# A change to a kernel

A Trainium2 kernel in raw Bass. Each change is traced through the code before it is run; then its result is given, and at the end why.

## The inputs

From the reference program:

~~~python
D_MODEL = 1024
BATCH = 1
SEQ = 256
DEPTH = 1
N_MIXERS = 2
RMS_EPS = 1e-5
SSD_EXPAND = 2
SSD_D_INNER = SSD_EXPAND * D_MODEL
SSD_HEADDIM = 64
SSD_N_HEADS = SSD_D_INNER // SSD_HEADDIM
SSD_N_GROUPS = 4
SSD_HEADS_PER_GROUP = SSD_N_HEADS // SSD_N_GROUPS
SSD_D_STATE = 128
SSD_D_CONV = 4
SSD_CHUNK = 128
SSD_GN = SSD_N_GROUPS * SSD_D_STATE
SSD_CONV_DIM = SSD_D_INNER + 2 * SSD_GN
SSD_IN_DIM = SSD_D_INNER + SSD_CONV_DIM + SSD_N_HEADS
DA_HEAD_DIM = 64
DA_N_HEADS = D_MODEL // (2 * DA_HEAD_DIM)
DA_Q_BLOCK = 128
MEM_LEN = 256
XA_N_HEADS = 4
XA_HEAD_DIM = D_MODEL // XA_N_HEADS
N_EXPERTS = 32
TOP_K = 4
D_FF = D_MODEL
SWIGLU_LIMIT = 7.0
SWIGLU_ALPHA = 1.702
MOE_BLOCK = 256
N_SSD_LAYERS = (DEPTH + N_MIXERS - 1) // N_MIXERS
N_DA_LAYERS = DEPTH // N_MIXERS
kernel_name = 'hybrid_ssd_diffattn_memxattn_moe'
~~~

The reference program's inputs, by name, type and shape:

~~~text
x: float32 [1, 256, 1024]
mem: float32 [1, 256, 1024]
mixer_norm: float32 [1, 1024]
xattn_norm: float32 [1, 1024]
mem_norm: float32 [1, 1024]
ffn_norm: float32 [1, 1024]
ssd_w_in: float32 [1, 1024, 5152]
ssd_conv_w: float32 [1, 4, 3072]
ssd_conv_b: float32 [1, 3072]
ssd_dt_bias: float32 [1, 32]
ssd_a_log: float32 [1, 32]
ssd_d: float32 [1, 32]
ssd_norm: float32 [1, 2048]
ssd_w_out: float32 [1, 2048, 1024]
da_w_qkv: float32 [0, 1024, 3072]
da_lambda_q1: float32 [0, 64]
da_lambda_k1: float32 [0, 64]
da_lambda_q2: float32 [0, 64]
da_lambda_k2: float32 [0, 64]
da_subln: float32 [0, 128]
da_w_o: float32 [0, 1024, 1024]
xa_w_q: float32 [1, 1024, 1024]
xa_w_kv: float32 [1, 1024, 2048]
xa_w_o: float32 [1, 1024, 1024]
moe_w_router: float32 [1, 1024, 32]
moe_b_router: float32 [1, 32]
moe_w_gate_up: float32 [1, 32, 1024, 2048]
moe_b_gate_up: float32 [1, 32, 2048]
moe_w_down: float32 [1, 32, 1024, 1024]
moe_b_down: float32 [1, 32, 1024]
final_norm: float32 [1024]
~~~

## The kernel

This version passes the check below. Parts that the changes do not touch are left out, as marked.

~~~python
from contextlib import ExitStack
import concourse.bass as bass
from concourse import mybir
F32 = mybir.dt.float32
F32R = mybir.dt.float32r
I32 = mybir.dt.int32
U32 = mybir.dt.uint32
ALU = mybir.AluOpType
ACT = mybir.ActivationFunctionType
AX_X = mybir.AxisListType.X
ds = bass.ds
P = 128
SEQ = 256
TC = SEQ // P
D = 1024
KD = D // P
DI = 2048
HEADS, HD, GROUPS, HPG = 32, 64, 4, 8
GW_ = DI // GROUPS
NCONV = 3072 // P
XH, XHD = 4, 256
NE, TOPK = 32, 4
SLOTS = 64
CHUNKS = SEQ // SLOTS
# ... lines 25 to 31 left out
WP = 4096
EP = 2048
# ... lines 34 to 36 left out
def build(nc, x, mem, mixer_norm, xattn_norm, mem_norm, ffn_norm, w_in, conv_w, conv_b, dt_bias, a_log,
          d_skip, ssd_norm, w_out, xa_w_q, xa_w_kv, xa_w_o, w_router, b_router, w_gate_up, b_gate_up,
          w_down, b_down, final_norm, out):
    with ExitStack() as ctx:
        def sb(name, shape, dt=F32):
            return ctx.enter_context(nc.sbuf_tensor(name, shape, dt))
        def sem(name):
            return ctx.enter_context(nc.semaphore(name))
# ... lines 45 to 51 left out
        sq, sq_at = big("sq", 2048)
        def part(base, first, end, r=None, **sizes):
            v = base[:, first:end]
            return v.rearrange(r, **sizes) if r else v
# ... lines 56 to 62 left out
        xr = part(mid, 6144, 8192, r="p (k s) -> p k s", k=KD)
# ... lines 64 to 84 left out
        rows_a = part(ring, 20480, 20608)
        rows_b = part(ring, 20608, 20736)
        bg_rows = part(ring, 10240, 10752)
        xn0 = part(ring, 4096, 6144, r="p (t n) -> p t n", t=TC)
        states = part(sq, 0, 2048, r="p (g n) -> p g n", g=GROUPS)
        xn2 = part(sq, 0, 2048, r="p (t n) -> p t n", t=TC)
# ... lines 91 to 96 stand in the diff
        at = [3072]
        def late(n, r=None, **kw):
            v = wring[:, at[0]:at[0] + n]
            at[0] += n
            return v.rearrange(r, **kw) if r else v
        g_fin = late(D)
        xn = late(2048, "p (t n) -> p t n", t=TC)
        xs = part(wring, 0, 1024, r="p (j k s) -> p j k s", j=2, k=KD)
        act = part(wring, 1024, 1536, r="p (k s) -> p k s", k=KD)
        onehot = part(wring, 1536, 1792, r="p (j t s) -> p j t s", j=2, t=TC)
        scat = part(wring, 1792, 2048, r="p (t s) -> p t s", t=TC)
        scatT = part(wring, 2048, 2304)
        gus = late(1024)
        gu = late(1024, "p (a j h s) -> p a j h s", a=2, j=4, h=2)
        sg = late(512, "p (j h s) -> p j h s", j=4, h=2)
        ysb = late(512)
        bdn = late(1024)
        cst = sb("cst", [P, 4, P])
# ... lines 115 to 122 stand in the diff
        eps = sb("eps", [P, 1])
        warm = sb("warm", [P, 1])
        nrm = sb("nrm", [P, 6, 2])
        rst = sb("rst", [P, 6, 2])
        dtv = sb("dtv", [P, TC, HEADS])
        dta = sb("dta", [P, TC, HEADS])
        dtb_ = sb("dtb_", [P, TC, HEADS])
        acm = sb("acm", [P, TC, HEADS])
        dec = sb("dec", [P, 2, HEADS])
        aneg = sb("aneg", [P, HEADS])
        ssu = sb("ssu", [P, 8])
        rsu = sb("rsu", [P, 8])
        att = sb("att", [P, 3, 8])
# ... lines 136 to 148 stand in the diff
        pick = sb("pick", [P, 16])
        lst = sb("lst", [1, 48])
        lst_i = sb("lst_i", [1, 48], I32)
        ps = [ctx.enter_context(nc.psum_tensor(f"ps{b}", [P, 512], F32)) for b in range(8)]
        (ld_x, ld_mem, ld_rows, ld_small, ld_bg, ld_g, ld_bdn, ld_wdt, ld_wrt, cst_step, cst_done) = (
            sem(n) for n in ("ld_x", "ld_mem", "ld_rows", "ld_small", "ld_bg", "ld_g", "ld_bdn", "ld_wdt",
                             "ld_wrt", "cst_step", "cst_done"))
        w_ready = [sem(f"w_ready{s}") for s in range(3)]
        g_ready = [sem(f"g_ready{s}") for s in range(GP)]
        d_ready = [sem(f"d_ready{s}") for s in range(DP)]
        (par_ps, par_sb, std, normed, nt_ps, nt_dve, nt_act, dt_ps, dt_e, dt_s, da_ok, ac_ps,
         u_ps, conv_done, silu_done, z_ps, z_done, xs_ps, xs_done, bt_ps, bt_sb, dec_in, dec_ok) = (
            sem(n) for n in ("par_ps", "par_sb", "std", "normed", "nt_ps", "nt_dve",
# ... lines 162 to 164 left out
        (du_ok, prep_ps, diff_ok, cb_ok, exp_ok, mt_ok, main_ps, st_ok, xde_ok, y_read, u_ok, ssu_ok, kv_ps,
         kv_sb, stdu, un_ok, ut_ps, ut_hi, ut_lo, wo_ps, h_ok) = (
            sem(n) for n in ("du_ok", "prep_ps", "diff_ok", "cb_ok", "exp_ok", "mt_ok", "main_ps", "st_ok",
                             "xde_ok", "y_read", "u_ok", "ssu_ok", "kv_ps", "kv_sb", "stdu", "un_ok", "ut_ps",
                             "ut_hi", "ut_lo", "wo_ps", "h_ok"))
        (q_ps, q_sb, sc_ps, nmax, pexp, pn_ok, pT_ps, pT_sb, pv_ps, pv_sb) = (
            sem(n) for n in ("q_ps", "q_sb", "sc_ps", "nmax", "pexp", "pn_ok", "pT_ps", "pT_sb", "pv_ps",
                             "pv_sb"))
        (rt_ps, lmax, rexp, mask_ok, gate_ok, rank_ps, cnt_ps, val_ok, pos_ps, pick_ok, lst_ps, lst_ok) = (
            sem(n) for n in ("rt_ps", "lmax", "rexp", "mask_ok", "gate_ok", "rank_ps", "cnt_ps", "val_ok",
                             "pos_ps", "pick_ok", "lst_ps", "lst_ok"))
# ... lines 176 to 181 stand in the diff
                             "up_b", "sg_ok", "act_ok", "dn_used", "y_ok", "scat_ok", "st_ps", "sT_ok", "fin_ps",
                             "fsum", "stdf", "o_ok", "ld_out"))
        def cols(w, row0, c0):
            return w[row0:row0 + D, c0:c0 + 512].rearrange("(k p) n -> p k n", p=P)
        pieces = [cols(w_in, 0, DI + DI), cols(w_in, 0, DI + DI + 512)]
        pieces += [cols(w_in, 0, DI + 512 * n) for n in range(4)]
# ... lines 188 to 207 left out
        SPLIT = (2, 3, 4, 5, 6, 7, 8, 9, 13, 14, 15, 16, 18, 19, 20, 21)
# ... lines 209 to 211 left out
        HI_AT = (even, over_zs, even, over_zs) + (even, odd, even, odd) + 4 * late_
# ... lines 213 to 215 left out
        def w_parts(n, k):
            base, slot = HI_AT[SPLIT.index(n)][k // 4]
            c0 = EP * slot + 512 * (k % 4)
            return base[:, c0:c0 + 512], wlo[:, WP * (n % 3) + 512 * k:WP * (n % 3) + 512 * (k + 1)]
        def w_half(n, half):
            base, slot = HI_AT[SPLIT.index(n)][half]
            c0 = WP * (n % 3) + EP * half
# ... lines 223 to 233 left out
        def load_gate_up(sp, e, s):
            sp.dma_start(gu_w(s), gu_dram[e, s, :, :, :]).then_inc(g_ready[s], 16)
        def load_down(sp, e, s):
            sp.dma_start(dn_w(s), dn_dram[e, s, :, :, :]).then_inc(d_ready[s], 16)
        block = ctx.enter_context(nc.Block())
        @block.sync
# ... lines 240 to 249 stand in the diff
                sp.dma_start(small[:, n, :], v.partition_broadcast(P)).then_inc(ld_small, 16)
            sp.dma_start(b_rt[:, :], b_router.partition_broadcast(P)).then_inc(ld_small, 16)
            sp.dma_start(bg_rows, b_gate_up.rearrange("e (f q) -> (e f) q", q=512)).then_inc(ld_bg, 16)
# ... lines 253 to 260 stand in the diff
                sp.dma_start(wpiece(n), pieces[n]).then_inc(w_ready[n % 3], 16)
            sp.wait_ge(sc_ps, XH)
            sp.dma_start(g_ffn, ffn_norm.partition_broadcast(P)).then_inc(ld_g, 16)
            sp.wait_ge(pT_ps, XH)
            for s in range(GP):
                load_gate_up(sp, 0, s)
            sp.wait_ge(wo_ps, 10)
            for s in range(DP):
                load_down(sp, 0, s)
            sp.dma_start(bdn[0:NE, :], b_down).then_inc(ld_bdn, 16)
            sp.dma_start(g_fin, final_norm.partition_broadcast(P)).then_inc(ld_gf, 16)
            def reload_gate_up(e, i, c):
                for s in range(GP):
                    sp.wait_ge(gu_used, 2 * GP * i + (GP * (c - 1) + s + 1))
                    load_gate_up(sp, e, s)
            def reload_down(e, i, c):
                for s in range(DP):
                    sp.wait_ge(dn_used, 2 * DP * i + (DP * (c - 1) + s + 1))
# ... lines 279 to 285 left out
            sp.wait_ge(lst_ok, 1)
# ... lines 287 to 293 left out
            for t in range(TC):
                sp.wait_ge(o_ok, t + 1)
                sp.dma_start(out[P * t:P * (t + 1), :], h[:, t, :]).then_inc(ld_out, 16)
            sp.wait_ge(ld_out, 16 * TC)
        @block.gpsimd
        def _(pool):
            step = [0]
            def settle(ins):
                ins.then_inc(cst_step, 1)
                step[0] += 1
                pool.wait_ge(cst_step, step[0])
            nc.gpsimd.memset(eps[:, :], EPS)
            nc.gpsimd.memset(ident, 0.0)
            settle(nc.gpsimd.memset(cst[:, 1:4, :], 1.0))
            nc.gpsimd.affine_select(out=ident, in_=ident, compare_op=ALU.not_equal, fill=1.0, base=0,
                                    pattern=[[-1, P]], channel_multiplier=1)
            nc.gpsimd.affine_select(out=tri, in_=tri, compare_op=ALU.is_ge, fill=0.0, base=0,
# ... lines 311 to 317 stand in the diff
                settle(nc.gpsimd.iota(col_i[r, 1:2], pattern=[[0, 1]], base=0, channel_multiplier=1))
                least = SLOTS * chunk if chunk else 2 * SEQ
                settle(nc.gpsimd.iota(col_i[r, 2:3], pattern=[[0, 1]], base=least, channel_multiplier=0))
            nc.gpsimd.tensor_copy(iota[:, :], iota_i[:, :])
            nc.gpsimd.tensor_copy(col[:, :], col_i[:, :]).then_inc(cst_done, 1)
            pool.wait_ge(da_ok, 1)
            pool.wait_ge(z_ps, 8)
            for i in range(2 * GROUPS):
# ... lines 326 to 329 left out
                nc.gpsimd.tensor_tensor(du[:, i % 2, :, :], tri.unsqueeze(1).to_broadcast([P, HPG, P]),
                                        a.unsqueeze(2).to_broadcast([P, HPG, P]), ALU.mult).then_inc(du_ok, 1)
        @block.tensor
        def _(pe):
            mm, tr = nc.tensor.matmul, nc.tensor.transpose
            def take(n):
# ... lines 336 to 344 stand in the diff
                    for b in range(4):
                        for k in (2 * b, 2 * b + 1):
                            at_ = (k % 2) * SEQ + t * P
                            last = tr(ps[bank0 + b][:, at_:at_ + P], src[:, t, k * P:(k + 1) * P], ident)
                        if t == TC - 1:
                            last.then_inc(nt_ps, 1)
                    if t == 0 and filler:
                        filler(t)
            def await_nt(n):
                pe.wait_ge(nt_dve, 4 * n + 4)
                pe.wait_ge(nt_act, 4 * n + 4)
            norm_transposes(0, xn0)
            await_nt(0)
            def dt_and_biases():
# ... lines 359 to 367 left out
                last.then_inc(par_ps, 1)
            def project_T(n, banks, src, done, guard):
                w = take(n)
                for b in range(2):
                    guard(b)
                    for m in range(2):
                        for k in range(KD):
                            c0 = (2 * b + m) * P
# ... lines 376 to 389 left out
            def split_T(n, banks, x_hl, done, guard):
                for b in range(2):
                    guard(b)
                    for m in range(2):
                        for k in range(KD):
# ... lines 395 to 397 left out
                            c0, dst = (2 * b + m) * P, ps[banks[b]][:, SEQ * m:SEQ * (m + 1)]
# ... lines 399 to 415 left out
            for q in range(4):
# ... lines 417 to 426 left out
                if q == 0:
                    pe.wait_ge(par_sb, 2)
# ... lines 429 to 455 left out
            def keys_values(quarter):
                i, half = quarter // 2, quarter // 2 % 2
# ... lines 458 to 461 left out
                if i < 4:
                    m = quarter % 2
                    for k in range(KD):
                        c0 = (2 * half + m) * P
# ... lines 466 to 473 left out
            def scan(i):
# ... lines 475 to 478 left out
                for j in range(HPG):
                    c0 = GW_ * g + HD * j
                    last = mm(ps[5][:, HD * j:HD * (j + 1)], mt[:, i % 2, j, :], xd[:, c, c0:c0 + HD],
                              start=True, stop=True)
                if c == 0:
# ... lines 484 to 487 left out
                    mm(ps[6][:, :], btok[:, g, :], xde, start=True, stop=True).then_inc(main_ps, 1)
# ... lines 489 to 527 left out
            await_nt(2)
# ... lines 529 to 539 left out
            for hd in range(XH):
# ... lines 541 to 543 left out
                for mc in range(2):
                    for t in range(TC):
                        at_ = mc * SEQ + t * P
                        last = tr(ps[4 + hd][:, at_:at_ + P], pr[:, t, hd, P * mc:P * (mc + 1)], ident)
                last.then_inc(pT_ps, 1)
            for hd in range(XH):
                pe.wait_ge(pT_sb, hd + 1)
                for dv in range(2):
                    for mc in range(2):
                        c0 = XHD * hd + P * dv
                        last = mm(ps[hd][:, SEQ * dv:SEQ * (dv + 1)], vb[:, mc, c0:c0 + P], prT[:, hd, mc, :],
# ... lines 555 to 575 stand in the diff
            mm(ps[1][:, NE:2 * NE], ones, mask[:, 0, :], start=False, stop=True).then_inc(rank_ps, 1)
            G_BANK, D_BANK = 3, 2
            def gather(i, c, buf):
                pe.wait_ge(hot_ok, 2 * i + (c + 1))
                for k in range(KD):
                    for t in range(TC):
                        last = mm(ps[G_BANK][:, SLOTS * k:SLOTS * (k + 1)], xn[:, t, P * k:P * (k + 1)],
                                  onehot[:, buf, t, :], start=t == 0, stop=t == TC - 1)
                last.then_inc(gathered, 1)
            def scatter_transpose(i, c):
                pe.wait_ge(scat_ok, 2 * i + (c + 1))
                for t in range(TC):
# ... lines 588 to 595 stand in the diff
                        k = 2 * s + kk
                        for a in range(2):
                            for half in range(2):
                                c0 = 1024 * a + 512 * half
                                last = mm(ps[a][SLOTS * half:SLOTS * (half + 1), :], xs[:, buf, 4 * kk + s, :],
                                          w[:, kk, c0:c0 + 512], start=k == 0, stop=k == KD - 1)
                    last.then_inc(gu_used, 1)
            def transposes(i, c):
                pe.wait_ge(gus_act, 2 * i + (c + 1))
                pe.wait_ge(gus_dve, 2 * i + (c + 1))
                for a in range(2):
                    for j in range(4):
                        c0 = 512 * a + P * j
                        last = tr(ps[a][:, P * j:P * (j + 1)], gus[:, c0:c0 + P], ident)
                    last.then_inc(t_ps, 1)
            def down(i, c):
                pe.wait_ge(act_ok, 2 * i + (c + 1))
                pe.wait_ge(sT_ok, 2 * i + (c + 2))
                for s in range(DP):
                    pe.wait_ge(d_ready[s], 32 * i + 16 * (c + 1))
                    w = dn_w(s)
                    for kk in range(4):
                        k = 4 * s + kk
                        for half in range(2):
                            last = mm(ps[D_BANK][SLOTS * half:SLOTS * (half + 1), :], act[:, k, :],
                                      w[:, kk, 512 * half:512 * (half + 1)], start=k == 0, stop=k == KD - 1)
                    last.then_inc(dn_used, 1)
            def scatter(i, c):
                pe.wait_ge(y_ok, 2 * i + (c + 1))
                for t in range(TC):
                    for half in range(2):
# ... lines 627 to 633 stand in the diff
            last.then_inc(st_ps, 1)
            gate_up(0, 0, 0)
            gather(0, 1, 1)
            pe.wait_ge(ld_bdn, 16)
            pe.wait_ge(sT_ok, 1)
            for n in range(2):
# ... lines 640 to 645 stand in the diff
            pe.wait_ge(val_ok, 1)
            mm(ps[D_BANK][:, 66:67], stri, cnt[:, 0:1], start=True, stop=True).then_inc(pos_ps, 1)
            pe.wait_ge(pick_ok, 1)
            mm(ps[D_BANK][0:1, 0:16], col[:, 0:1], pick[:, :], start=True, stop=True)
            mm(ps[D_BANK][0:1, 16:32], col[:, 1:2], pick[:, :], start=True, stop=True)
            mm(ps[D_BANK][0:1, 32:33], cnt[:, 0:1], ones[:, 0:1], start=True, stop=True).then_inc(lst_ps, 1)
# ... lines 652 to 671 left out
            with pe.Fori(0, EXTRA_PAIRS, 1) as q:
                with pe.If(extra > 2 * q):
                    for c in (NE, NE + 1):
                        pe.wait_ge(xs_ok, 2 * q + c)
# ... lines 676 to 683 left out
            mm(ps[0][:, 0:1], ones, ones[:, 0:1], start=True, stop=True).then_inc(fin_ps, 1)
        @block.scalar
        def _(act_):
            def fn(out_, in_, func, **kw):
                return nc.scalar.activation(out_, in_, func, **kw)
            act_.dma_start(rows_a[0:96, :], conv_w.rearrange("j (c p) -> (j c) p", p=P)).then_inc(ld_rows, 16)
            act_.dma_start(rows_a[96:120, :], conv_b.rearrange("(c p) -> c p", p=P)).then_inc(ld_rows, 16)
            for r0, v in ((0, mixer_norm), (8, xattn_norm)):
                act_.dma_start(rows_b[r0:r0 + KD, :], v.rearrange("(c p) -> c p", p=P)).then_inc(ld_rows, 16)
            def norm_stats(n, src, junk):
                for t in range(TC):
                    if n >= 2:
                        act_.wait_ge(h_ok, 4 * (n - 2) + 2 * t + 2)
                    fn(junk[:, t, :], src[:, t, :], ACT.Square, accum_out=nrm[:, n, t:t + 1])
                    act_.drain()
                    fn(nrm[:, n, t:t + 1], nrm[:, n, t:t + 1], ACT.Sqrt, bias=eps[:, 0:1],
                       scale=1.0 / D).then_inc(std, 1)
# ... lines 701 to 703 left out
            def norm_out(n, dst, gains, bank0=0):
                for k in range(4, KD):
                    act_.wait_ge(nt_ps, 4 * n + k // 2 + 1)
                    src = ps[bank0 + k // 2][:, SEQ * (k % 2):SEQ * (k % 2 + 1)]
                    scale = 1.0 if gains is None else parT[:, gains + k:gains + k + 1]
                    fn(dst[:, k, :], src, ACT.Copy, scale=scale).then_inc(nt_act, 1)
            def w_hi(n, half):
# ... lines 711 to 716 left out
                fn(hi, raw_, ACT.Copy).then_inc(wh_ok, 1)
# ... lines 718 to 721 left out
            act_.wait_ge(par_sb, 1)
# ... lines 723 to 725 left out
            fn(xz[0], xT[:, :, :], ACT.Copy).then_inc(xz_hi, 1)
# ... lines 727 to 734 left out
            def tap(n):
                p, b = n // 2, n % 2
                c0 = (16 + 4 * p if p < 2 else 4 * (p - 2)) + 2 * b
# ... lines 738 to 740 left out
                for m in range(2):
                    w = convw_c + 3 * NCONV + c0 + m
                    last = fn(cv[:, n % 4, m, :], ps[2 * (p % 2) + b][:, SEQ * m:SEQ * (m + 1)], ACT.Identity,
                              scale=parT[:, w:w + 1], bias=parT[:, convb_c + c0 + m:convb_c + c0 + m + 1])
# ... lines 745 to 776 left out
            def state_out(i):
                if i % 2 == 0:
                    act_.wait_ge(main_ps, i + 1)
                    fn(states[:, i // 2, :], ps[6][:, :], ACT.Copy).then_inc(st_ok, 1)
            def kv_out(i):
                act_.wait_ge(kv_ps, i + 1)
                src = ps[KV_BANK[i]][:, :]
                if i < 4:
                    fn(kT[:, 2 * i:2 * i + 2, :], src.rearrange("p (m s) -> p m s", m=2),
                       ACT.Copy).then_inc(kv_sb, 1)
                else:
                    n = (i - 4) // 2
                    fn(vb[:, i % 2, 512 * n:512 * (n + 1)], src, ACT.Copy).then_inc(kv_sb, 1)
            for i in range(2 * GROUPS):
                act_.wait_ge(diff_ok, i + 1)
                fn(mt[:, i % 2, :, :], mt[:, i % 2, :, :], ACT.Exp).then_inc(exp_ok, 1)
# ... lines 793 to 799 left out
            fn(rsu[:, :], ssu[:, :], ACT.Sqrt, bias=eps[:, 0:1], scale=1.0 / GW_).then_inc(stdu, 1)
# ... lines 801 to 806 left out
            for j in range(8):
                act_.wait_ge(ut_ps, j + 1)
                for k in (2 * j, 2 * j + 1):
                    last = fn(uTh[:, k, :], ps[(j + 2) % 4][:, SEQ * (k % 2):SEQ * (k % 2 + 1)], ACT.Copy,
                              scale=parT[:, g_ssd + k:g_ssd + k + 1])
# ... lines 812 to 819 left out
            for b in range(4):
                act_.wait_ge(nt_ps, 8 + b + 1)
                for k in (2 * b, 2 * b + 1):
                    last = fn(xq[0][:, k, :], ps[b][:, SEQ * (k % 2):SEQ * (k % 2 + 1)], ACT.Copy,
                              scale=parT[:, g_xa + k:g_xa + k + 1])
# ... lines 825 to 828 left out
            for b in range(4):
                act_.wait_ge(q_ps, b + 1)
                fn(qT[:, 2 * b:2 * b + 2, :], ps[4 + b][:, :].rearrange("p (m s) -> p m s", m=2), ACT.Copy,
                   scale=XHD ** -0.5).then_inc(q_sb, 1)
            for hd in range(XH):
                act_.wait_ge(nmax, hd + 1)
                for t in range(TC):
                    n = 2 * hd + t
                    last = fn(pr[:, t, hd, :], ps[hd][:, SEQ * t:SEQ * (t + 1)], ACT.Exp,
                              bias=att[:, 0, n:n + 1], accum_out=att[:, 1, n:n + 1])
                last.then_inc(pexp, 1)
            kv_out(7)
            for hd in range(XH):
                act_.wait_ge(pv_ps, hd + 1)
                fn(xo[0][:, 2 * hd:2 * hd + 2, :], ps[hd][:, :].rearrange("p (m s) -> p m s", m=2),
                   ACT.Copy).then_inc(oh_ok, 1)
# ... lines 845 to 848 left out
            def tokens_out(i, c, buf):
                act_.wait_ge(gathered, 2 * i + (c + 1))
                fn(xs[:, buf, :, :], ps[3][:, :].rearrange("p (k s) -> p k s", k=KD), ACT.Copy).then_inc(xs_ok, 1)
            def scatter_out(i, c):
                act_.wait_ge(st_ps, 2 * i + (c + 1))
                fn(scatT[:, :], ps[2][:, 0:SEQ], ACT.Copy).then_inc(sT_ok, 1)
            def gate_out(i, c):
                act_.wait_ge(gu_used, 2 * GP * i + GP * (c + 1))
                fn(gus[:, 0:512].rearrange("p (j q) -> p j q", j=4), ps[0][:, :].rearrange("p (q j) -> p j q", j=4),
                   ACT.Copy).then_inc(gus_act, 1)
            def sigmoid(i, c):
                act_.wait_ge(gate_b, 2 * i + (c + 1))
                fn(sg[:, :, :, :], gu[:, 0, :, :, :], ACT.Sigmoid, scale=ALPHA).then_inc(sg_ok, 1)
# ... lines 862 to 875 stand in the diff
            sigmoid(0, 0)
            def regular(i, c, buf, more=True):
                scatter_out(i, c)
                gate_out(i, c)
                if more:
                    tokens_out(i, c + 1, 1 - buf)
# ... lines 882 to 901 left out
            for t in range(TC):
                for n in range(2):
                    last = fn(xn[:, t, 512 * n:512 * (n + 1)], ps[4 + 2 * n + t][:, :], ACT.Square,
                              accum_out=nrm[:, 4 + t, n:n + 1])
                last.then_inc(fsum, 1)
            for t in range(TC):
                act_.wait_ge(fadd, t + 1)
                fn(rst[:, 4, t:t + 1], rst[:, 4, t:t + 1], ACT.Sqrt, bias=eps[:, 0:1],
                   scale=1.0 / D).then_inc(stdf, 1)
        @block.vector
# ... lines 912 to 920 stand in the diff
                dve.drain()
                if gains is None:
                    v.tensor_scalar(dst[:, t, :], src[:, t, :], rst[:, n, t:t + 1], None,
                                    ALU.mult).then_inc(normed, 1)
                else:
                    v.scalar_tensor_tensor(out=dst[:, t, :].rearrange("q (k p) -> q k p", k=2),
                                           in0=src[:, t, :].rearrange("q (p k) -> q k p", k=2), scalar=rst[:, n, t:t + 1],
                                           in1=gains.rearrange("q (p k) -> q k p", k=2), op0=ALU.mult,
                                           op1=ALU.mult).then_inc(normed, 1)
            def norm_out(n, dst, gains, bank0=0):
                for k in range(4):
                    dve.wait_ge(nt_ps, 4 * n + k // 2 + 1)
                    src = ps[bank0 + k // 2][:, SEQ * (k % 2):SEQ * (k % 2 + 1)]
                    if gains is None:
                        v.tensor_copy(dst[:, k, :], src).then_inc(nt_dve, 1)
                    else:
                        v.tensor_scalar(dst[:, k, :], src, parT[:, gains + k:gains + k + 1], None,
                                        ALU.mult).then_inc(nt_dve, 1)
            def w_lo(n, half):
                raw_, hi, lo_ = w_half(n, half)
                dve.wait_ge(wh_ok, 2 * SPLIT.index(n) + half + 1)
# ... lines 942 to 984 left out
            dve.wait_ge(par_ps, 2)
            v.tensor_copy(bguT[:, :].rearrange("p (r j) -> p j r", j=4),
                          ps[5][:, :].rearrange("p (j r) -> p j r", j=4)).then_inc(par_sb, 1)
            for n in range(12):
# ... lines 989 to 994 left out
                c0 = (16 + 4 * p if p < 2 else 4 * (p - 2)) + 2 * b
# ... lines 996 to 1038 left out
            for i in range(2 * GROUPS):
                g, c = i // 2, i % 2
                gs, hs = slice(GW_ * g, GW_ * (g + 1)), slice(HPG * g, HPG * (g + 1))
                if c == 0:
                    dve.wait_ge(dec_ok, 1)
                    v.tensor_tensor(by_head(xde), by_head(xd[:, 0, gs]), spread(dec[:, 0, hs]),
                                    ALU.mult).then_inc(xde_ok, 1)
                dve.wait_ge(exp_ok, i + 1)
                v.tensor_tensor(mt[:, i % 2, :, :], mt[:, i % 2, :, :],
                                cbm[:, i % 2, :].unsqueeze(1).to_broadcast([P, HPG, P]), ALU.mult).then_inc(mt_ok, 1)
# ... lines 1049 to 1053 left out
                v.tensor_tensor(yb[:, c, gs], yb[:, c, gs], ps[5][:, :], ALU.add).then_inc(y_read, 1)
# ... lines 1055 to 1058 left out
                v.tensor_tensor(yb[:, c, gs], yb[:, c, gs], zs[:, c, gs], ALU.mult).then_inc(u_ok, 1)
# ... lines 1060 to 1062 left out
            for i in range(2 * GROUPS):
                g, c = i // 2, i % 2
                gs = slice(GW_ * g, GW_ * (g + 1))
                v.tensor_scalar(yb[:, c, gs], yb[:, c, gs], rsu[:, i:i + 1], None, ALU.mult).then_inc(un_ok, 1)
# ... lines 1067 to 1080 left out
            def add_out(first, t):
                for n in range(2):
                    dve.wait_ge(wo_ps, first + 2 * t + n)
                    r = h[:, t, 512 * n:512 * (n + 1)]
                    v.tensor_tensor(r, r, ps[4 + 2 * n + t][:, :], ALU.add).then_inc(h_ok, 1)
# ... lines 1086 to 1099 left out
            for hd in range(XH):
                dve.wait_ge(sc_ps, hd + 1)
                v.tensor_reduce(att[:, 0, 2 * hd:2 * hd + 2], ps[hd][:, :].rearrange("p (t m) -> p t m", t=TC),
                                AX_X, ALU.max, negate=True).then_inc(nmax, 1)
            for hd in range(XH):
# ... lines 1105 to 1107 left out
                for t in range(TC):
                    n = 2 * hd + t
                    v.tensor_scalar(pr[:, t, hd, :], pr[:, t, hd, :], att[:, 2, n:n + 1], None,
                                    ALU.mult).then_inc(pn_ok, 1)
# ... lines 1112 to 1114 left out
            for hd in range(XH):
                dve.wait_ge(oh_ok, hd + 1)
                dst = slice(2 * hd, 2 * hd + 2)
                v.tensor_tensor(xo[1][:, dst, :], ps[hd][:, :].rearrange("p (m s) -> p m s", m=2),
                                xo[0][:, dst, :].bitcast(F32), ALU.subtract).then_inc(pv_sb, 1)
                if hd >= 2:
# ... lines 1121 to 1135 stand in the diff
            dve.drain()
            v.tensor_scalar(gsum[:, :, 0], mx8[:, :, 0], -1.0, None, ALU.mult).then_inc(lmax, 1)
# ... lines 1138 to 1173 stand in the diff
                    last = v.tensor_scalar(onehot[:, buf, t, :], iota[:, 0:SLOTS], rank[:, t, ds(column, 1)], None,
                                           ALU.is_equal)
                last.then_inc(hot_ok, 1)
            def scatter_rows(column, expert):
                for t in range(TC):
                    last = v.tensor_scalar(scat[:, t, :], iota[:, :], rank[:, t, ds(column, 1)],
                                           gate[:, t, ds(expert, 1)], ALU.is_equal, ALU.mult)
# ... lines 1181 to 1185 left out
            def swiglu(i, c, expert):
# ... lines 1187 to 1195 left out
                v.tensor_scalar(gu[:, 1, :, :, :], gu[:, 1, :, :, :], LIMIT, -LIMIT, ALU.min, ALU.max).then_inc(up_b, 1)
                dve.drain()
                v.scalar_tensor_tensor(out=gu[:, 1, :, :, :], in0=gu[:, 1, :, :, :], scalar=1.0,
                                       in1=gu[:, 0, :, :, :], op0=ALU.add, op1=ALU.mult)
                dve.drain()
                dve.wait_ge(sg_ok, 2 * i + (c + 1))
# ... lines 1202 to 1220 stand in the diff
            v.tensor_copy(lst[0:1, 16:33], ps[2][0:1, 16:33])
            dve.drain()
            v.tensor_copy(lst_i[0:1, 0:33], lst[0:1, 0:33]).then_inc(lst_ok, 1)
            swiglu(0, 0, 0)
            def regular(i, c, buf, more=True):
                if more:
                    dve.wait_ge(gathered, 2 * i + c)
# ... lines 1228 to 1237 left out
            with dve.Fori(0, EXTRA_PAIRS, 1) as q:
                with dve.If(extra > 2 * q):
                    for j in range(2):
# ... lines 1241 to 1243 left out
                        dve.wait_ge(gathered, 2 * q + c)
# ... lines 1245 to 1250 left out
            for t in range(TC):
                dve.wait_ge(fsum, t + 1)
                v.tensor_tensor(rst[:, 4, t:t + 1], nrm[:, 4 + t, 0:1], nrm[:, 4 + t, 1:2], ALU.add).then_inc(fadd, 1)
# ... lines 1254 to 1282 left out
~~~

## The check

Each version is built for the chip and then run in the instruction-level simulator with its race detector on. The run must end, and the outputs must be finite and agree with the reference within bounds. A version can fail by a data race, a semaphore race, a deadlock, NaN or inf, wrong values, a read of memory that it has not written, or a refusal by the build. The simulator fills memory that was never written with NaN and refuses most reads of bytes that still belong to an earlier tile.

## Change 1, to the kernel above

~~~diff
--- before.py
+++ after.py
@@ -91,6 +91,8 @@
         qT = part(sq, 0, 2048, r="p (k s) -> p k s", k=KD)
         g_ffn = part(sq, 0, D)
         mask4 = part(sq, D, D + 2 * NCOL, r="p (t c) -> p t c", t=TC)
+        eq = part(sq, 1280, 1536)
+        lgT = part(sq, 1536, 1792)
         pr = part(ring, 6144, 8192, r="p (t h m) -> p t h m", t=TC, h=XH)
         prT = part(mid, 4096, 6144, r="p (h c s) -> p h c s", h=XH, c=2)
         wslot = [part(wring, WP * s, WP * (s + 1)) for s in range(3)]
@@ -115,8 +117,8 @@
         ident, tri, stri, ones = (cst[:, n, :] for n in range(4))
         wdt = sb("wdt", [P, KD, HEADS])
         wrt = sb("wrt", [P, KD, NE])
-        parT = sb("parT", [P, 160])
-        convw_c, convb_c, g_mix, g_xa, g_mem, g_ssd = 0, 96, 120, 128, 136, 144
+        parT = sb("parT", [P, 168])
+        convw_c, convb_c, g_mix, g_xa, g_mem, g_ssd, g_rt = 0, 96, 120, 128, 136, 144, 160
         bguT = sb("bguT", [P, NE * 16])
         small = sb("small", [P, 3, HEADS])
         b_rt = sb("b_rt", [P, NE])
@@ -136,13 +138,15 @@
         lg = sb("lg", [P, TC, NE])
         mx8 = sb("mx8", [P, TC, 8])
         ix8 = sb("ix8", [P, TC, 8], U32)
-        ix8f = sb("ix8f", [P, TC, 8])
+        ix4f = sb("ix4f", [P, TOPK, TC])
         mask = sb("mask", [P, TC, NE])
         gate = sb("gate", [P, TC, NE])
         gsum = sb("gsum", [P, TC, 2])
         rank = sb("rank", [P, TC, NCOL + 4])
         iota_i = sb("iota_i", [P, 2 * SLOTS], I32)
         iota = sb("iota", [P, 2 * SLOTS])
+        iota0 = sb("iota0", [P, NE])
+        sel = sb("sel", [P, NE])
         col_i = sb("col_i", [P, 3], I32)
         col = sb("col", [P, 3])
         cnt = sb("cnt", [P, 3])
@@ -176,6 +180,9 @@
         fadd, ld_gf, wh_ok, wl_ok, xz_hi, oh_ok = (
             sem(n) for n in ("fadd", "ld_gf", "wh_ok", "wl_ok", "xz_hi", "oh_ok"))
         tap_ok = sem("tap_ok")
+        hT_ps, hT_act, hT_dve, wrt_ok, lgT_ok, lg_ps, mask4_ok, first_half, first_xs = (
+            sem(n) for n in ("hT_ps", "hT_act", "hT_dve", "wrt_ok", "lgT_ok", "lg_ps", "mask4_ok", "first_half",
+                             "first_xs"))
         (hot_ok, gathered, xs_ok, gu_used, gus_act, gus_dve, t_ps, gate_b, up_b, sg_ok, act_ok, dn_used, y_ok,
          scat_ok, st_ps, sT_ok, fin_ps, fsum, stdf, o_ok, ld_out) = (
             sem(n) for n in ("hot_ok", "gathered", "xs_ok", "gu_used", "gus_act", "gus_dve", "t_ps", "gate_b",
@@ -240,10 +247,10 @@
         def _(sp):
             for t in range(TC):
                 sp.dma_start(h[:, t, :], x[P * t:P * (t + 1), :]).then_inc(ld_x, 16)
-            for r0, v in ((16, mem_norm), (24, ssd_norm)):
+            for r0, v in ((16, mem_norm), (24, ssd_norm), (40, ffn_norm)):
                 n = v.shape[0] // P
                 sp.dma_start(rows_b[r0:r0 + n, :], v.rearrange("(c p) -> c p", p=P)).then_inc(ld_rows, 16)
-            sp.wait_ge(ld_rows, 96)
+            sp.wait_ge(ld_rows, 112)
             sp.dma_start(wpiece(0), pieces[0]).then_inc(w_ready[0], 16)
             sp.dma_start(wdt[:, :, :], w_in[:, 5120:5152].rearrange("(k p) n -> p k n", p=P)).then_inc(ld_wdt, 16)
             for n, v in enumerate((dt_bias, a_log, d_skip)):
@@ -253,8 +260,7 @@
             sp.dma_start(wpiece(1), pieces[1]).then_inc(w_ready[1], 16)
             sp.dma_start(vb[:, :, :], mem.rearrange("(t p) d -> p t d", p=P)).then_inc(ld_mem, 16)
             sp.dma_start(wpiece(2), pieces[2]).then_inc(w_ready[2], 16)
-            sp.dma_start(wrt[:, :, :].rearrange("p (s k) n -> p s k n", k=2),
-                         w_router.rearrange("(s p k) n -> p s k n", p=P, k=2)).then_inc(ld_wrt, 16)
+            sp.dma_start(wrt[:, :, :], w_router.rearrange("(k p) n -> p k n", p=P)).then_inc(ld_wrt, 16)
             for n in range(3, len(pieces)):
                 signal, count = used(n - 3)
                 sp.wait_ge(signal, count)
@@ -311,7 +317,7 @@
                                     pattern=[[1, P]], channel_multiplier=-1)
             settle(nc.gpsimd.affine_select(out=stri, in_=stri, compare_op=ALU.is_gt, fill=0.0, base=0,
                                            pattern=[[1, P]], channel_multiplier=-1))
-            settle(nc.gpsimd.iota(iota_i[:, :], pattern=[[0, 2], [1, SLOTS]], base=0, channel_multiplier=0))
+            settle(nc.gpsimd.iota(iota_i[:, :], pattern=[[0, 2], [1, SLOTS]], base=1, channel_multiplier=0))
             for chunk in range(CHUNKS):
                 r = slice(NE * chunk, NE * (chunk + 1))
                 settle(nc.gpsimd.iota(col_i[r, 0:1], pattern=[[0, 1]], base=NE * chunk - DUMMY, channel_multiplier=1))
@@ -336,9 +342,9 @@
                 pe.wait_ge(w_ready[n % 3], 16 * (n // 3 + 1))
                 return wpiece(n)
             pe.wait_ge(cst_done, 1)
-            pe.wait_ge(ld_rows, 96)
+            pe.wait_ge(ld_rows, 112)
             tr(ps[7][:, 0:120], rows_a[0:120, :], ident[0:120, 0:120])
-            tr(ps[7][:, 128:168], rows_b[0:40, :], ident[0:40, 0:40]).then_inc(par_ps, 1)
+            tr(ps[7][:, 128:176], rows_b[0:48, :], ident[0:48, 0:48]).then_inc(par_ps, 1)
             def norm_transposes(n, src, bank0=0, filler=None):
                 for t in range(TC):
                     pe.wait_ge(normed, 2 * n + t + 1)
@@ -555,21 +561,32 @@
                                   start=mc == 0, stop=mc == 1)
                 last.then_inc(pv_ps, 1)
             pe.wait_ge(pv_sb, XH)
+            def ffn_transposes(t):
+                for half in range(2):
+                    pe.wait_ge(h_ok, 4 + 2 * t + half + 1)
+                    for k in range(4 * half, 4 * half + 4):
+                        last = tr(ps[2 * t + half][:, P * (k % 4):P * (k % 4 + 1)], h[:, t, P * k:P * (k + 1)], ident)
+                    last.then_inc(hT_ps, 1)
             for t in range(TC):
                 for n in range(2):
+                    if t == 1 and n == 1:
+                        ffn_transposes(0)
                     split_tokens(W_O + n, t, 4 + 2 * n + t, xo).then_inc(wo_ps, 1)
-            def start_sums(t):
+            ffn_transposes(1)
+            pe.wait_ge(wrt_ok, 1)
+            for half in range(2):
+                pe.wait_ge((hT_act, hT_dve)[half], 2)
+                for j in range(4):
+                    last = mm(ps[0][NE * j:NE * (j + 1), 0:SEQ], wrt[:, 4 * half + j, :], xr[:, 4 * half + j, :],
+                              start=half == 0, stop=half == 1)
+            last.then_inc(rt_ps, 1)
+            pe.wait_ge(lgT_ok, 1)
+            for t in range(TC):
+                last = mm(ps[2][:, NE * t:NE * (t + 1)], lgT[:, P * t:P * (t + 1)], sel[:, :], start=True, stop=True)
+            last.then_inc(lg_ps, 1)
+            for t in range(TC):
                 for n in range(2):
                     mm(ps[4 + 2 * n + t][:, :], ident, h[:, t, 512 * n:512 * (n + 1)], start=True, stop=True)
-            norm_transposes(3, xn, 0, start_sums)
-            await_nt(3)
-            pe.wait_ge(ld_wrt, 16)
-            for t in range(TC):
-                for k in range(KD):
-                    last = mm(ps[0][:, NE * t:NE * (t + 1)], xr[:, k, P * t:P * (t + 1)], wrt[:, 2 * (k % 4) + k // 4, :],
-                              start=k == 0, stop=k == KD - 1)
-            last.then_inc(rt_ps, 1)
-            start_sums(1)
             pe.wait_ge(mask_ok, 1)
             mm(ps[1][:, 0:NE], stri, mask[:, 0, :], start=True, stop=True)
             mm(ps[1][:, NE:2 * NE], stri, mask[:, 1, :], start=True, stop=False)
@@ -588,8 +605,12 @@
                     last = tr(ps[D_BANK][:, P * t:P * (t + 1)], scat[:, t, :], ident)
                 last.then_inc(st_ps, 1)
             def gate_up(i, c, buf):
-                pe.wait_ge(xs_ok, 2 * i + (c + 1))
+                first = isinstance(i, int) and 2 * i + c == 0
+                if not first:
+                    pe.wait_ge(xs_ok, 2 * i + (c + 1))
                 for s in range(GP):
+                    if first and s % 2 == 0:
+                        pe.wait_ge((first_xs, xs_ok)[s // 2], 1)
                     pe.wait_ge(g_ready[s], 32 * i + 16 * (c + 1))
                     w = gu_w(s)
                     for kk in range(2):
@@ -627,7 +648,15 @@
                         r = slice(SLOTS * half, SLOTS * (half + 1))
                         mm(ps[4 + 2 * half + t][:, :], scatT[r, P * t:P * (t + 1)], ysb[r, :], start=False, stop=True,
                            skip_group_check=True)
-            gather(0, 0, 0)
+            pe.wait_ge(hot_ok, 1)
+            pe.wait_ge(normed, 2 * 3 + TC)
+            for first in range(2):
+                for s in (2 * first, 2 * first + 1):
+                    for k in (s, 4 + s):
+                        for t in range(TC):
+                            last = mm(ps[G_BANK][:, SLOTS * k:SLOTS * (k + 1)], xn[:, t, P * k:P * (k + 1)],
+                                      onehot[:, 0, t, :], start=t == 0, stop=t == TC - 1)
+                last.then_inc((first_half, gathered)[first], 1)
             pe.wait_ge(scat_ok, 1)
             for t in range(TC):
                 last = tr(ps[D_BANK][:, P * t:P * (t + 1)], scat[:, t, :], ident)
@@ -640,6 +669,7 @@
                 for t in range(TC):
                     mm(ps[4 + 2 * n + t][:, :], scatT[0:NE, P * t:P * (t + 1)], bdn[0:NE, 512 * n:512 * (n + 1)],
                        start=False, stop=True, skip_group_check=True)
+            pe.wait_ge(mask4_ok, 1)
             for t in range(TC):
                 last = mm(ps[D_BANK][:, 64:65], mask4[:, t, :], ones[:, 0:1], start=t == 0, stop=t == TC - 1)
             last.then_inc(cnt_ps, 1)
@@ -862,14 +892,36 @@
             def down_out(i, c):
                 act_.wait_ge(dn_used, 2 * DP * i + DP * (c + 1))
                 fn(ysb[:, :], ps[2][:, :], ACT.Copy).then_inc(y_ok, 1)
+            def hT_out(t):
+                act_.wait_ge(hT_ps, 2 * t + 1)
+                fn(xr[:, 0:4, P * t:P * (t + 1)], ps[2 * t][:, :].rearrange("p (k s) -> p k s", k=4),
+                   ACT.Copy).then_inc(hT_act, 1)
             load_sqrt()
-            norm_stats(3, h, xn)
-            norm_out(3, xr, None)
+            act_.wait_ge(h_ok, 6)
+            fn(xn[:, 0, :], h[:, 0, :], ACT.Square, accum_out=nrm[:, 3, 0:1])
+            act_.drain()
+            fn(nrm[:, 3, 0:1], nrm[:, 3, 0:1], ACT.Sqrt, bias=eps[:, 0:1], scale=1.0 / D).then_inc(std, 1)
+            hT_out(0)
+            act_.wait_ge(h_ok, 7)
+            fn(xn[:, 1, 0:512], h[:, 1, 0:512], ACT.Square, accum_out=nrm[:, 5, 0:1])
+            act_.drain()
+            fn(nrm[:, 5, 1:2], nrm[:, 5, 0:1], ACT.Identity, bias=eps[:, 0:1], scale=1.0 / D)
+            hT_out(1)
+            act_.wait_ge(h_ok, 8)
+            fn(xn[:, 1, 512:1024], h[:, 1, 512:1024], ACT.Square, accum_out=nrm[:, 3, 1:2])
+            act_.drain()
+            fn(nrm[:, 3, 1:2], nrm[:, 3, 1:2], ACT.Sqrt, bias=nrm[:, 5, 1:2], scale=1.0 / D).then_inc(std, 1)
+            act_.wait_ge(rt_ps, 1)
+            fn(lgT, ps[0][:, 0:SEQ], ACT.Copy).then_inc(lgT_ok, 1)
             act_.wait_ge(lmax, 1)
             for t in range(TC):
                 last = fn(gate[:, t, :], lg[:, t, :], ACT.Exp, bias=gsum[:, t, 0:1])
             last.then_inc(rexp, 1)
-            tokens_out(0, 0, 0)
+            for first in range(2):
+                act_.wait_ge((first_half, gathered)[first], 1)
+                fn(xs[:, 0, :, :].rearrange("p (k s) c -> p k s c", k=2)[:, :, 2 * first:2 * first + 2, :],
+                   ps[3][:, :].rearrange("p (k s c) -> p k s c", k=2, s=4)[:, :, 2 * first:2 * first + 2, :],
+                   ACT.Copy).then_inc((first_xs, xs_ok)[first], 1)
             scatter_out(0, 0)
             gate_out(0, 0)
             tokens_out(0, 1, 1)
@@ -912,9 +964,12 @@
         def _(dve):
             v = nc.vector
             dve.wait_ge(cst_done, 1)
+            v.tensor_scalar(iota0[:, :], iota[:, 0:NE], -1.0, None, ALU.add)
+            dve.drain()
+            v.tensor_scalar(sel[:, :], iota0[:, :], col[:, 1:2], None, ALU.is_equal)
             dve.wait_ge(par_ps, 1)
             v.tensor_copy(parT[:, 0:120], ps[7][:, 0:120])
-            v.tensor_copy(parT[:, 120:160], ps[7][:, 128:168]).then_inc(par_sb, 1)
+            v.tensor_copy(parT[:, 120:168], ps[7][:, 128:176]).then_inc(par_sb, 1)
             def norm_chunk(n, t, dst, src, gains=None):
                 dve.wait_ge(std, 2 * n + t + 1)
                 v.reciprocal(rst[:, n, t:t + 1], nrm[:, n, t:t + 1])
@@ -1121,15 +1176,26 @@
                     w_lo(W_O, hd - 2)
             w_lo(W_O + 1, 0)
             w_lo(W_O + 1, 1)
+            dve.wait_ge(ld_wrt, 16)
+            v.tensor_tensor(wrt[:, :, :], wrt[:, :, :], parT[:, g_rt:g_rt + KD].unsqueeze(2).to_broadcast([P, KD, NE]),
+                            ALU.mult).then_inc(wrt_ok, 1)
             v.memset(rank[:, :, NCOL:NCOL + 4], -1.0)
             dve.wait_ge(ld_g, 16)
+            def hT_out(t):
+                dve.wait_ge(hT_ps, 2 * t + 2)
+                v.tensor_copy(xr[:, 4:8, P * t:P * (t + 1)],
+                              ps[2 * t + 1][:, :].rearrange("p (k s) -> p k s", k=4)).then_inc(hT_dve, 1)
             for t in range(TC):
                 add_out(7, t)
+                if t == 1:
+                    hT_out(1)
                 norm_chunk(3, t, xn, h, g_ffn)
-            norm_out(3, xr, None)
-            dve.wait_ge(rt_ps, 1)
-            v.tensor_tensor(lg[:, :, :], ps[0][:, 0:2 * NE].rearrange("p (t n) -> p t n", t=TC),
-                            b_rt[:, :].unsqueeze(1).to_broadcast([P, TC, NE]), ALU.add)
+                if t == 0:
+                    hT_out(0)
+            dve.wait_ge(lg_ps, 1)
+            for t in range(TC):
+                v.scalar_tensor_tensor(out=lg[:, t, :], in0=ps[2][:, NE * t:NE * (t + 1)], scalar=rst[:, 3, t:t + 1],
+                                       in1=b_rt[:, :], op0=ALU.mult, op1=ALU.add)
             dve.drain()
             for t in range(TC):
                 v.max(mx8[:, t, :], lg[:, t, :])
@@ -1138,36 +1204,25 @@
             for t in range(TC):
                 v.max_index(ix8[:, t, :], mx8[:, t, :], lg[:, t, :])
             dve.drain()
-            v.tensor_copy(ix8f[:, :, :], ix8[:, :, :])
-            dve.drain()
-            for t in range(TC):
-                v.tensor_scalar(mask[:, t, :], iota[:, 0:NE], ix8f[:, t, 0:1], None, ALU.is_equal)
-            for n in range(1, TOPK):
-                dve.drain()
-                for t in range(TC):
-                    v.scalar_tensor_tensor(out=mask[:, t, :], in0=iota[:, 0:NE], scalar=ix8f[:, t, n:n + 1],
-                                           in1=mask[:, t, :], op0=ALU.is_equal, op1=ALU.add)
-            dve.drain()
-            for t in range(TC):
-                last = v.tensor_copy(mask4[:, t, :].rearrange("p (c e) -> p c e", e=NE),
-                                     mask[:, t, :].unsqueeze(1).to_broadcast([P, CHUNKS, NE]))
-            last.then_inc(mask_ok, 1)
+            v.tensor_copy(ix4f[:, :, :].rearrange("p n t -> p t n"), ix8[:, :, 0:TOPK])
+            dve.drain()
+            v.tensor_tensor(eq.rearrange("p (m e) -> p m e", e=NE),
+                            iota0[:, :].unsqueeze(1).to_broadcast([P, TOPK * TC, NE]),
+                            ix4f[:, :, :].rearrange("p n t -> p (n t)").unsqueeze(2).to_broadcast([P, TOPK * TC, NE]),
+                            ALU.is_equal)
+            dve.drain()
+            v.tensor_reduce(mask[:, :, :].rearrange("p t e -> p (t e)"), eq.rearrange("p (n x) -> p x n", n=TOPK),
+                            AX_X, ALU.add).then_inc(mask_ok, 1)
+            dve.drain()
             dve.wait_ge(rexp, 1)
             v.tensor_tensor(gate[:, :, :], gate[:, :, :], mask[:, :, :], ALU.mult)
             dve.drain()
             v.tensor_reduce(gsum[:, :, 1], gate[:, :, :], AX_X, ALU.add)
             dve.drain()
             v.reciprocal(gsum[:, :, 0], gsum[:, :, 1])
-            dve.drain()
-            v.tensor_tensor(gate[:, :, :], gate[:, :, :], gsum[:, :, 0].unsqueeze(2).to_broadcast([P, TC, NE]),
-                            ALU.mult).then_inc(gate_ok, 1)
             dve.wait_ge(rank_ps, 1)
             v.scalar_tensor_tensor(out=rank[:, :, 0:NE], in0=ps[1][:, 0:2 * NE].rearrange("p (t n) -> p t n", t=TC),
                                    scalar=1.0, in1=mask[:, :, :], op0=ALU.add, op1=ALU.mult)
-            dve.drain()
-            for chunk in range(CHUNKS - 1, -1, -1):
-                v.tensor_scalar(rank[:, :, NE * chunk:NE * (chunk + 1)], rank[:, :, 0:NE],
-                                -1.0 - SLOTS * chunk, None, ALU.add)
             dve.drain()
             def one_hot(buf, column):
                 for t in range(TC):
@@ -1202,19 +1257,28 @@
                 v.tensor_tensor(act[:, :, :].rearrange("p (h j) s -> p j h s", h=2), gu[:, 1, :, :, :],
                                 sg[:, :, :, :], ALU.mult).then_inc(act_ok, 1)
             one_hot(0, 0)
+            v.tensor_tensor(gate[:, :, :], gate[:, :, :], gsum[:, :, 0].unsqueeze(2).to_broadcast([P, TC, NE]),
+                            ALU.mult).then_inc(gate_ok, 1)
             v.memset(scat[:, :, :], 0.0)
             dve.drain()
             v.tensor_copy(scat[:, :, 0:NE], gate[:, :, :]).then_inc(scat_ok, 1)
             one_hot(1, 1)
+            for t in range(TC):
+                last = v.tensor_copy(mask4[:, t, :].rearrange("p (c e) -> p c e", e=NE),
+                                     mask[:, t, :].unsqueeze(1).to_broadcast([P, CHUNKS, NE]))
+            last.then_inc(mask4_ok, 1)
             dve.wait_ge(st_ps, 1)
             scatter_rows(0, 0)
+            for chunk in range(1, CHUNKS):
+                v.tensor_scalar(rank[:, :, NE * chunk:NE * (chunk + 1)], rank[:, :, 0:NE], -1.0 * SLOTS * chunk, None,
+                                ALU.add)
             up_out(0, 0)
             dve.wait_ge(cnt_ps, 1)
             v.tensor_tensor(cnt[:, 0:1], ps[2][:, 64:65], col[:, 2:3], ALU.is_gt).then_inc(val_ok, 1)
             dve.wait_ge(pos_ps, 1)
             v.tensor_copy(cnt[:, 1:2], ps[2][:, 66:67])
             dve.drain()
-            v.tensor_scalar(pick[:, :], iota[:, 0:16], cnt[:, 1:2], cnt[:, 0:1], ALU.is_equal,
+            v.tensor_scalar(pick[:, :], iota0[:, 0:16], cnt[:, 1:2], cnt[:, 0:1], ALU.is_equal,
                             ALU.mult).then_inc(pick_ok, 1)
             dve.wait_ge(lst_ps, 1)
             v.tensor_scalar(lst[0:1, 0:16], ps[2][0:1, 0:16], float(DUMMY), None, ALU.add)
~~~

### Trace

1. Hunks in order.
- `eq`, `lgT`: new views of `sq`, columns 1280–1536 and 1536–1792.
- `parT` grows to 168 columns, with `g_rt` = 160.
- `ix8f` becomes `ix4f`; `iota0` and `sel` are new.
- Nine semaphores are added.
- SP: `ffn_norm` goes to `rows_b` rows 40–47, `ld_rows` becomes 112, and `wrt` is loaded in plain `(k p)` order.
- Pool: `iota` base becomes 1.
- PE head: 48 rows of `rows_b` are transposed.
- PE router: raw `h` is transposed into banks 0–3, router in bank 0, column-group sum in bank 2; the sums start later.
- `gate_up`: split first wait. First gather: split into two halves in bank 3. PE waits `mask4_ok`.
- ACT: `hT_out`, hand-written statistics, `lgT`, split copy of bank 3 to `xs`.
- DVE: `iota0`/`sel`, `parT`, `wrt` scaling, `hT_out`, new logits, new mask, rank without the −1, later `gate`, `mask4` and chunk ranks, `pick` from `iota0`.

2. Space in `sq`. `NCOL` is not printed; `mask4` holds CHUNKS × NE = 4 × 32 = 128 columns per t, so it ends at 1024 + 256 = 1280. `eq` starts there and `lgT` ends at 1792, inside 2048. `qT` shares these bytes; its readers are the scores, and `sc_ps`, awaited by DVE and followed through `nmax` by ACT, ends them. No overlap remains.

3. Parameter rows. `ld_rows` increments: four from ACT, three from SP, 7 × 16 = 112. Rows are 16–23 mem, 24–39 ssd, 40–47 ffn, and row 40 lands at `parT` column 120 + 40 = 160 = `g_rt`. All 48 rows are written before the transpose. Row c holds features 128c + p, which matches `wrt` in `(k p)` order and `h[:, t, P * k:P * (k + 1)]`.

4. Does the new PE wait inside the output projection deadlock? PE issues `wo_ps` 7, 8, 9, then waits `h_ok` 5 and 6. DVE's `add_out(7, 0)` gives those from `wo_ps` 7 and 8, after `ld_wrt` and `ld_g`, neither of which depends on `wo_ps` 10. DVE then waits `std` 7, which ACT gives after `h_ok` 6, and `hT_ps` 2, which PE gives before its last projection. `wo_ps` 10 follows, then `h_ok` 7 and 8, `hT_ps` 3 and 4, `std` 8. There is no cycle.

5. Banks 0–3 for `ffn_transposes`. The earlier pv contents are read by ACT, then DVE, and `pe.wait_ge(pv_sb, XH)` closes that. ACT reads bank 2t and DVE bank 2t+1; each `hT_ps` increment ends one bank and PE moves to another. `xr` is now written while the t=1, n=1 projection may still read `xo` and the split weights. Where those live is in left-out lines, so nothing is concluded from it.

6. Statistics for t=1. `nrm[:, 5, 1:2]` = sum/D + eps, then `Sqrt` with `scale=1.0 / D` and that bias gives sqrt of the mean plus eps. The bias producer is followed by another Square and `act_.drain()` before its use. `rst` is drained in `norm_chunk` before the logits use it.

7. Router. Half 0 starts and half 1 stops each of four groups in `ps[0][NE * j:NE * (j + 1), 0:SEQ]`. The output starts are 0, 32, 64, 96, so each group has its own quadrant and `start` cannot clear another's bits. `lgT` becomes [128, 256]; `sel[p, e]` is 1 where e = p mod 32, because `col_i[r, 1:2]` counts 0–31 in each block. The sum over p gives `ps[2]` [token, 32]. Bank 0 is free by `hT_act` 2, and bank 2 was read by ACT in its second `hT_out`, under the same wait. The logits take one PSUM input and a pointer scalar, which is legal.

8. Mask and rank. `eq` is ordered m = 2n + t; viewed `(n x)` with n=4, x = 32t + e, and the sum over n fills `mask` in (t e) order. Rank is now 1.. for chosen tokens and 0 otherwise; `iota` is 1–64, so slot 0 matches rank 1 and unchosen tokens never match. Chunk c subtracts 64c, and the dummy columns hold −1. `pick` uses `iota0`, 0–15, as its zero-based position needs. Chunk ranks are first needed through dynamic columns after `lst`, with drains between. `gsum` is drained before the moved `gate` product.

9. The first gather. Is bank 3 free at its start? DVE read it in `hT_out(1)`, and `hT_dve` 2 was awaited. `normed` 8 covers `xn`, and `hot_ok` 1 covers `onehot`. PE then runs first=0: k = 0, 4, 1, 5, two matmuls each, eight in all, writing columns 0–127 and 256–383 of `ps[3]`, and the last increments `first_half`. First=1 goes on at once with k = 2, 6, 3, 7 into columns 128–255 and 384–511 of the same `ps[3]`. No PE wait lies between the two halves.

10. What does ACT do meanwhile? `act_.wait_ge((first_half, gathered)[first], 1)` with first=0 passes after the eighth matmul. ACT then reads `ps[3][:, :].rearrange(...)[:, :, 0:2, :]`, all 128 partitions, while PE's ninth to sixteenth matmuls write all 128 partitions. Do the disjoint columns save it? `ps[3]` is `[P, 512]` F32, exactly one 2 KiB bank. The Trainium skill's PSUM page says two engines on one bank × quadrant at once collide even at disjoint columns; the hardware does not arbitrate, and the reader mostly gets wrong data. It asks for semaphores by bank and quadrant, not address.

11. Could some other wait order them? ACT's copy for first=0 signals `first_xs`, which PE awaits only in `gate_up(0, 0, 0)`, after the second half has been issued. `gathered` orders only ACT's second copy. So ACT's first read of bank 3 and PE's last eight writes have no order in either direction, and both start from the same event. This suspicion does not close.

12. Remaining places. The split `gate_up` waits use s=0 on `first_xs` and s=2 on `xs_ok`. Stage s reads `xs` rows s and 4+s, and the first copy fills s = 0, 1 for both, so the data are right. `xs_ok` still reaches 1 after the first token set, so later counts hold. `mask4_ok` is incremented after `one_hot(1, 1)` without needing `cnt_ps`, so no cycle arises. The other bank splits, `hT_ps` among them, change bank at each signal; only the first gather does not.

13. Weighing. Values, counts and spaces agree wherever lines are printed. The one fault found is that ACT reads bank 3 after `first_half` while PE is still writing bank 3. It is built into the code, since PE never waits there. The forecast is a data race in the form of a PSUM bank conflict. What doubt remains is whether the detector judges by bank or by bytes, and the left-out placement of `xo`.

Verdict before the run: it fails with a data race (chance of passing: 30 in 100).

### Result

The version failed with a data race.

~~~text
PsumBankConflict: PSUM bank conflict (core 0): Activation READ(ps3) and the earlier PE WRITE(ps3) both use PSUM bank 3, partitions 0-31, and nothing orders them: the earlier instruction is PE instruction #1550 and engine Activation is only synchronized with PE instructions through #1542.
Prior Instruction I-2267 :  PE Matmult out=[dt.float32@ps3_set+448:[[512, 128], [1, 64]]] in=[dt.float32@wring_set+1600:[[12288, 128], [1, 64]], dt.float32@wring_set+6016:[[12288, 128], [1, 128]]] start_tensor_calc=False stop_tensor_calc=True tile_size=(128, 128) tile_position=(0, 0)  update:S[gathered]++1
Current Instruction I-3274 : ACT Activation wait:S[first_half]>=1 out=[dt.float32@wring_set:[[12288, 128], [256, 2], [1, 128]]] in=[dt.float32@ps3_set:[[512, 128], [256, 2], [1, 128]], 0, 1, 0] func=ActivationFunctionType.Copy  update:S[first_xs]++1
~~~

## Trying a fix

Steps 10 and 11 found it: ACT's copy I-3274 waits for `first_half` (PE #1542) and reads bank 3, unordered with PE #1550, which increments `gathered`. Two banks are needed. Bank 2 can hold the first half, provided the `scat` transposes await `first_xs`, which `gate_up` needs anyway.

~~~diff
--- before.py
+++ after.py
@@ -655,8 +655,10 @@
                     for k in (s, 4 + s):
                         for t in range(TC):
-                            last = mm(ps[G_BANK][:, SLOTS * k:SLOTS * (k + 1)], xn[:, t, P * k:P * (k + 1)],
+                            last = mm(ps[(D_BANK, G_BANK)[first]][:, SLOTS * k:SLOTS * (k + 1)],
+                                      xn[:, t, P * k:P * (k + 1)],
                                       onehot[:, 0, t, :], start=t == 0, stop=t == TC - 1)
                 last.then_inc((first_half, gathered)[first], 1)
             pe.wait_ge(scat_ok, 1)
+            pe.wait_ge(first_xs, 1)
             for t in range(TC):
                 last = tr(ps[D_BANK][:, P * t:P * (t + 1)], scat[:, t, :], ident)
@@ -921,5 +923,5 @@
                 act_.wait_ge((first_half, gathered)[first], 1)
                 fn(xs[:, 0, :, :].rearrange("p (k s) c -> p k s c", k=2)[:, :, 2 * first:2 * first + 2, :],
-                   ps[3][:, :].rearrange("p (k s c) -> p k s c", k=2, s=4)[:, :, 2 * first:2 * first + 2, :],
+                   ps[2 + first][:, :].rearrange("p (k s c) -> p k s c", k=2, s=4)[:, :, 2 * first:2 * first + 2, :],
                    ACT.Copy).then_inc((first_xs, xs_ok)[first], 1)
             scatter_out(0, 0)
~~~

ACT reads bank 2 while PE writes bank 3. DVE's logit reads of bank 2 end before `hot_ok`, and `first_xs` keeps the transposes behind ACT's read. The next gather into bank 3 follows `xs_ok` inside `gate_up`. ACT needs nothing from the transposes before `first_xs`, so no cycle appears. A later fault, hidden so far in left-out lines or in the new rank values, remains the main risk. Chance of passing: 87 in 100.

The patched version passed the check.

The passing run confirms that the conflict on bank 3 is gone and that the moved half raises no other fault; the patched version was not run on a chip. The patch cures the fault. The `scat` transposes can no longer overlap ACT's first copy. "Two banks are needed" is false for order alone: a PE wait for `first_xs` between the halves would order them, at the price of the overlap.

## Why change 1 failed

The rule that decides the case, from the message and the Trainium skill's PSUM page, is that two engines on one bank and quadrant need an order whatever the columns. Before the change, `gathered` followed the whole gather, so ACT read the bank only after its last matmul.

On a chip (not run), the page measured TensorE writes against ScalarE reads overlapping in one bank and quadrant: `PSUM_COLLISION`, and the colliding reads mostly return wrong data. A chip would be harmed wherever the two overlap in time.

The trace in hindsight. The forecast of the first run was right. Steps 9 to 11 decided it, with the right pair of accesses: matmuls nine to sixteen against ACT's first copy, which agrees with 1550 − 1542 = 8.

Step 11's "both start from the same event" is false: PE's ninth matmul waits for no signal, and only ACT's copy waits for `first_half`. The lack of order stands.

The result settles step 13's doubt about the detector: columns 448–511 and columns 0–127, 256–383 are disjoint, and it still reported bank 3. Step 5's doubt about `xo` rests on left-out lines, but the patched version keeps the `xr` writes and that projection unchanged, so the check found no race there. Step 2 inferred 128 columns for `NCOL`, whose definition is not printed.

To carry over. When one signal for a finished PSUM result is split into two so that a reader can start early, check that the matmuls after the first signal write another bank or other quadrants, or wait until the reader has finished, since disjoint columns of one bank do not keep two engines apart.
